# A change to a kernel

A Trainium2 kernel in raw Bass. Each change is traced through the code before it is run; then its result is given, and at the end why.

## The inputs

From the reference program:

~~~python
D_MODEL = 2048
BATCH = 1
SEQ = 512
DEPTH = 2
DEC_BATCH = 8
DEC_SEQ = 8
PAST_LEN = 2048
PAGE_SIZE = 128
D_A = D_MODEL // 2
HD_A = 64
N_Q_A = D_A // HD_A
N_KV_A = 4
GROUP_A = N_Q_A // N_KV_A
WINDOW = 128
D_B = D_MODEL // 2
DK_B = 128
DV_B = 128
H_B = D_B // DV_B
D_QKV_B = 2 * H_B * DK_B + H_B * DV_B
DN_CONV = 4
DN_CHUNK = 64
D_C = D_MODEL
CF_CONV = 31
N_EVEN = (DEPTH + 1) // 2
N_ODD = DEPTH // 2
D_IN_EVEN = N_Q_A * HD_A + 2 * N_KV_A * HD_A + D_A + D_QKV_B + 2 * H_B + D_B
D_IN_ODD = 3 * D_C
EPS = 1e-6
kernel_name = 'hybrid_swa_gdn_conformer_step'
_drawn_inputs = setup_inputs
def setup_inputs(seed: int = 0) -> dict:
    key = jax.random.key(seed)
    ks = jax.random.split(key, 24)
    f32 = jnp.float32
    def nrm(k, shape, scale):
        return jax.random.normal(k, shape, f32) * scale
    buf = min(WINDOW, PAST_LEN)
    dt = jnp.exp(jax.random.uniform(ks[12], (N_EVEN, H_B), f32, math.log(1e-3), math.log(1e-1)))
    return {
        'x_prompt': nrm(ks[0], (BATCH, SEQ, D_MODEL), 1.0),
        'x_sample': nrm(ks[1], (DEC_BATCH, DEC_SEQ, D_MODEL), 1.0),
        'cache_win_k': nrm(ks[2], (N_EVEN, DEC_BATCH, buf, N_KV_A, HD_A), 1.0),
        'cache_win_v': nrm(ks[3], (N_EVEN, DEC_BATCH, buf, N_KV_A, HD_A), 1.0),
        'state_dn': nrm(ks[4], (N_EVEN, DEC_BATCH, H_B, DK_B, DV_B), 0.1),
        'state_dn_conv': nrm(ks[5], (N_EVEN, DEC_BATCH, DN_CONV - 1, D_QKV_B), 1.0),
        'state_cf_conv': nrm(ks[6], (N_ODD, DEC_BATCH, CF_CONV - 1, D_C), 1.0),
        'norm_gain': 1.0 + nrm(ks[7], (DEPTH, D_MODEL), 0.02),
        'w_in_even': nrm(ks[8], (N_EVEN, D_MODEL, D_IN_EVEN), D_MODEL ** -0.5),
        'w_out_even': nrm(ks[9], (N_EVEN, D_A + D_B, D_MODEL), (D_A + D_B) ** -0.5),
        'attn_sinks': nrm(ks[10], (N_EVEN, N_Q_A), 0.5),
        'dn_conv_w': nrm(ks[11], (N_EVEN, DN_CONV, D_QKV_B), DN_CONV ** -0.5),
        'dn_a_log': jnp.log(jax.random.uniform(ks[13], (N_EVEN, H_B), f32, 1.0, 16.0)),
        'dn_dt_bias': dt + jnp.log(-jnp.expm1(-dt)),
        'dn_norm_gain': 1.0 + nrm(ks[14], (N_EVEN, DV_B), 0.02),
        'w_in_odd': nrm(ks[15], (N_ODD, D_MODEL, D_IN_ODD), D_MODEL ** -0.5),
        'w_out_odd': nrm(ks[16], (N_ODD, D_C, D_MODEL), D_C ** -0.5),
        'cf_conv_w': nrm(ks[17], (N_ODD, CF_CONV, D_C), CF_CONV ** -0.5),
        'cf_conv_b': nrm(ks[18], (N_ODD, D_C), 0.02),
        'cf_ln_gain': 1.0 + nrm(ks[19], (N_ODD, D_C), 0.02),
        'cf_ln_bias': nrm(ks[20], (N_ODD, D_C), 0.02),
        'final_norm_gain': 1.0 + nrm(ks[21], (D_MODEL,), 0.02),
    }
def setup_inputs(seed=0):
    import zlib
    import numpy as np
    out = dict(_drawn_inputs(seed))
    spreads = {}
    factors = {'attn_sinks': 32.622,
     'dn_norm_gain': 7.064,
     'cf_conv_b': 4.439,
     'cf_ln_gain': 31.198,
     'cf_ln_bias': 30.246,
     'final_norm_gain': 7.609}
    for name, (base, spread) in spreads.items():
        noise = np.random.default_rng([zlib.crc32(name.encode()), seed]).standard_normal(out[name].shape)
        drawn = base * np.exp(spread * noise) if base else spread * noise
        out[name] = jnp.asarray(drawn.astype(out[name].dtype))
    for name, factor in factors.items():
        out[name] = (out[name] * factor).astype(out[name].dtype)
    return out
~~~

## The kernel

This version passes the check below. Parts that the changes do not touch are left out, as marked.

~~~python
from contextlib import ExitStack
import numpy as np
import concourse.bass as bass
from concourse import mybir
F32 = mybir.dt.float32
F32R = mybir.dt.float32r
ALU = mybir.AluOpType
ACT = mybir.ActivationFunctionType
AX_X = mybir.AxisListType.X
P = 128
D = 2048
KT = D // P
# ... lines 13 to 15 left out
NS = NB * NT
HP, HS = SEQ // 2, NS // 2
HALF = HP + HS
TOK = 2 * HALF
H = 8
W = 128
EPS = 1e-6
# ... lines 23 to 28 left out
N_HEAD, N_KV, N_Q, N_ZA = 1, 1 + 4 * H, 5 + 4 * H, 13 + 4 * H
# ... lines 30 to 32 left out
N_OUT1 = N_Z1 + KT
N_TILES = N_OUT1 + KT
C_ID, C_TRI, C_ONE = 0, 128, 256
# ... lines 36 to 46 left out
P_G0, P_G1, P_GF = 0, 16, 32
# ... lines 48 to 55 left out
N_PARAM = P_SINKS + 1
# ... lines 57 to 59 left out
    def at(self, name, it=0):
# ... lines 61 to 122 left out
def by_slot(order, after):
    plan, last = {}, 0
    for n in order:
        last = max(last, _at[after[n]])
# ... lines 127 to 148 left out
NORM_START, NORM_VG, NORM_LN, NORM_END = 0, 1, 3, 4
SUMS_START, SUMS_VG, SUMS_MEAN, SUMS_LN, SUMS_END = 1, 2, 4, 5, 6
# ... lines 151 to 156 stand in the diff
    return (c // 2) * HALF + (c % 2) * P
def hybrid_step(nc, x, wt, w_ab, const, param, dn_prev, state_in, k_cache, v_cache, cf_prev,
                y, win_k, win_v, dn_out, dnc_out, cf_out, cfs_out, swk_out, swv_out, sdn_out):
    x1_dram = nc.dram_tensor("x1_scratch", (KT, P, TOK), F32, kind="Internal").ap()
    g_dram = nc.dram_tensor("gate_rows", (H, SEQ), F32, kind="Internal").ap()
    with ExitStack() as ctx:
        def sb(name, shape, dt=F32):
            return ctx.enter_context(nc.sbuf_tensor(name, shape, dt))
        def sem(name):
            return ctx.enter_context(nc.semaphore(name))
        act_hi = sb("act_hi", [P, KT, TOK], F32R)
        act_lo = sb("act_lo", [P, KT, TOK], F32R)
        full = sb("full", [P, KT, TOK])
# ... lines 170 to 173 left out
        par = sb("par", [P, N_PARAM])
        small = sb("small", [P, 464])
        arena = sb("arena", [P, 12076])
        acc = ctx.enter_context(nc.psum_tensor("acc", [P, 2, 2, 512], F32))
        gp = ctx.enter_context(nc.psum_tensor("gp", [P, 4, 512], F32))
        ident, tri, ones = cst[:, C_ID:C_ID + P], cst[:, C_TRI:C_TRI + P], cst[:, C_ONE:C_ONE + P]
# ... lines 180 to 186 left out
        def bank4(lo, n=1):
# ... lines 188 to 227 left out
        on = fa[:, 3584:4096].rearrange("p (c t) -> p c t", t=P)
# ... lines 229 to 263 left out
        w_used = sem("w_used")
        acc_free = [sem("acc_free0"), sem("acc_free1")]
        ahi_done, alo_even, alo_odd = sem("ahi_done"), sem("alo_even"), sem("alo_odd")
        scaled, sq_used = sem("scaled"), sem("sq_used")
        sq_done, sq_summed = sem("sq_done"), sem("sq_summed")
        ones_set = sem("ones_set")
        norm_sum, var_ready, root = sem("norm_sum"), sem("var_ready"), sem("root")
        half_done, half_added = sem("half_done"), sem("half_added")
        root_wide, root_out = sem("root_wide"), sem("root_out")
# ... lines 273 to 285 left out
        gated, halved = sem("gated"), sem("halved")
# ... lines 287 to 304 left out
        fin_stored = sem("fin_stored")
# ... lines 306 to 350 left out
        sqb = [arena[:, 0:TOK], arena[:, TOK:2 * TOK]]
        res = [arena[:, 2 * TOK:3 * TOK], arena[:, 3 * TOK:4 * TOK]]
        ssq, rstd = arena[:, 4 * TOK:5 * TOK], arena[:, 5 * TOK:6 * TOK]
        rstd_ps = mean_ps = gp[:, 0:2, 0:HALF]
# ... lines 355 to 359 left out
        prod = [arena[:, o + 8 * TOK + i * SEQ:o + 8 * TOK + (i + 1) * SEQ] for i in range(3)]
        pacc = arena[:, o + 8 * TOK + 3 * SEQ:o + 8 * TOK + 4 * SEQ]
        c_odd = arena[:, o + 8 * TOK + 4 * SEQ:o + 8 * TOK + 4 * SEQ + NS]
        tg = [arena[:, 3 * TOK:4 * TOK], arena[:, o + TOK:o + 2 * TOK]]
        csum = ssq
        ms6, r6, one_col = tiny(6), tiny(6), tiny(1)
# ... lines 366 to 371 stand in the diff
        assert ZRING * TOK <= 6 * TOK + 2 * SEQ
        def acc_of(s):
# ... lines 374 to 379 stand in the diff
            return ap.unsqueeze(1).to_broadcast([ap.shape[0], g, ap.shape[1]])
        @block.sync
        def _(sp):
            def weights(n):
                for half in range(2):
                    sp.wait_ge(wlo_done, 2 * (n - N_HEAD) + half - 1)
                    sp.dma_start(w_raw[:, half, :], wt[n - N_HEAD, :, half * 1024:(half + 1) * 1024]) \
                        .then_inc(raw_in[half], 16)
            def first_weights(half):
                sp.dma_start(w_raw[:, half, :], wt[0, :, half * 1024:(half + 1) * 1024]).then_inc(raw_in[half], 16)
            first_weights(0)
            sp.dma_start(par[:, P_G0:P_G0 + KT], param[:, P_G0:P_G0 + KT]).then_inc(gain_in, 16)
            for i in range(8):
                sp.dma_start(full[:, 2 * i:2 * i + 2, :], x[2 * i:2 * i + 2].rearrange("k p t -> p k t")) \
                    .then_inc(x_in[i], 16)
                if i == 1:
                    sp.dma_start(wab, w_ab.rearrange("p (k c) -> p k c", c=32)).then_inc(wab_in, 16)
                if i == 2:
                    first_weights(1)
                if i == 4:
                    sp.dma_start(par[:, P_G1:N_PARAM], param[:, P_G1:N_PARAM]).then_inc(par_in, 16)
            sp.dma_start(ident, const[:, C_ID:C_ID + P]).then_inc(ident_in, 16)
            weights(N_HEAD + 1)
            sp.dma_start(cst[:, C_TRI:N_CONST], const[:, C_TRI:N_CONST]).then_inc(cst_in, 16)
            sp.dma_start(dnc[:, :, 1:9, :], dn_prev).then_inc(prev_in, 16)
            for n in range(N_HEAD + 2, N_Q):
                weights(n)
            def sampled_state(h):
                if h == 0:
                    sp.wait_ge(dve_h.sem, dve_h.at("y", H - 1))
                    sp.wait_ge(state_out, 16 * H)
                    sp.wait_ge(dnc_stored, 16)
# ... lines 412 to 422 left out
            for s in sdn_stored:
                sp.wait_ge(s, 16 * (H // 4))
            sp.wait_ge(ys_done, 1)
            sp.dma_start(kc, k_cache.rearrange("r p b t -> p r b t")).then_inc(kc_in, 16)
            sp.dma_start(vc, v_cache.rearrange("p (b d) -> p b d", b=NB)).then_inc(vc_in, 16)
            for n in range(N_ZA + 1, N_OUT0):
                weights(n)
            def out_section(n0, source):
                weights(n0)
                weights(n0 + 1)
                if n0 == N_OUT0:
                    sp.wait_ge(gated, 1)
                    sp.wait_ge(out_small, 16 * n_small)
                    sp.wait_ge(vnew_stored, 32)
                else:
                    sp.wait_ge(acc_free[0], N_VG // 2 + 1 + KT)
                    sp.wait_ge(x1_stored, 16 * X1_STORES)
                for j in range(2):
                    sp.dma_start(res[j], source[j]).then_inc(res_in[j], 16)
                for i in range(0, KT // 2 - 1):
                    for j in range(2):
                        weights(2 * i + (n0 + 2 + j))
                        sp.wait_ge(acc_free[1 - j], i + ((n0 + j) // 2 + 1))
                        sp.dma_start(res[j], source[2 * i + 2 + j]).then_inc(res_in[j], 16)
            out_section(N_OUT0, x)
            for i in range(0, KT // 2):
                for b in range(2):
                    weights(4 * i + (N_VG + 2 * b))
                    weights(4 * i + (N_VG + 2 * b + 1))
                    sp.wait_ge(u_free[b], i + 1)
                    sp.dma_start(u_s[b][:, :, 0:CP], cf_prev[2 * i + b]).then_inc(uprev_in[b], 16)
            for n in range(N_Z1, N_OUT1):
                weights(n)
            out_section(N_OUT1, x1_dram)
# ... lines 457 to 463 stand in the diff
        def _(pe):
            def proj(m, s, e, frees_act=False):
# ... lines 466 to 468 left out
                if e == 0 and not (isinstance(m, int) and m == 0):
                    pe.wait_ge(acc_free[s], m)
                for k in (2 * e, 2 * e + 1):
                    wk = slice(k * P, (k + 1) * P)
# ... lines 473 to 476 left out
                if e % 4 == 3:
                    ins.then_inc(w_used, 1)
# ... lines 479 to 483 left out
            def first_tile(n, turn):
                m, s = n // 2, n % 2
                pe.wait_ge(wlo_done, 4 * m + 2 * s)
                pe.wait_ge(acc_free[s], m)
                order = split_order(turn)
                for step in range(KT + LOW_LAG[turn]):
                    for low, pos in ((False, step), (True, step - LOW_LAG[turn])):
# ... lines 491 to 493 left out
                        wk = slice(k * P, (k + 1) * P)
                        if low:
                            pe.wait_ge((alo_even, alo_odd)[k % 2], LO_BASE[turn] + pos // 2 + 1)
                        else:
                            pe.wait_ge(ahi_done, HI_BASE[turn] + pos + 1)
                        for j, (w, a) in enumerate([(w_hi, act_lo)] if low else [(w_hi, act_hi), (w_lo, act_hi)]):
                            for i in range(2):
                                ins = pe.matmul(acc[:, s, i, 0:HALF], w[:, s, wk], a[:, k, i * HALF:(i + 1) * HALF],
                                                start=(not low and pos == 0 and j == 0), stop=(low and pos == KT - 1))
                ins.then_inc(w_used, 2)
            def sum_channels(source):
                for i in range(2):
# ... lines 506 to 530 stand in the diff
                    if a == 0 and k % 8 == 0:
                        pe.wait_ge(wlo_done, 2 * (n - N_HEAD) + k // 8 + 1)
                    if a == 0 and k == 0:
# ... lines 534 to 540 stand in the diff
                    if a == 0 and k == KT - 1:
                        ins.then_inc(half_done, 1)
                    for at, step in between:
                        if at == k:
                            step()
            def half_part(turn, n, a, low, between=()):
                m, s = n // 2, n % 2
                for k in range(KT):
                    wk = slice(k * P, (k + 1) * P)
                    if low:
# ... lines 551 to 553 left out
                        if a == 1 and k % 8 == 7:
                            ins.then_inc(w_used, 1)
                    else:
                        if a == 0 and k % 8 == 0:
                            pe.wait_ge(wlo_done, 2 * (n - N_HEAD) + k // 8 + 1)
                        if a == 0 and k == 0 and m:
                            pe.wait_ge(acc_free[s], m)
# ... lines 561 to 579 left out
            def start_tile():
                lag = LOW_LAG[0]
                for step in range(KT + lag):
                    if step < KT:
                        k = step
                        wk = slice(k * P, (k + 1) * P)
# ... lines 586 to 595 left out
                    if k >= 0:
                        wk = slice(k * P, (k + 1) * P)
                        pe.wait_ge((alo_even, alo_odd)[k % 2], k // 2 + 1)
                        for i in range(2):
                            ins = pe.matmul(acc[:, 1, i, 0:HALF], w_hi[:, 1, wk], act_lo[:, k, token_half(i)],
                                            start=False, stop=(k == KT - 1))
                    if step < KT and step % 4 == 3:
                        gate_columns(step // 4)
                ins.then_inc(w_used, 2)
# ... lines 605 to 615 stand in the diff
                pe.wait_ge(ab_out, 1)
                pe.wait_ge(cst_in, 16)
                for c in range(NC):
# ... lines 619 to 636 left out
            def head_step(it, kb, name):
# ... lines 638 to 660 left out
                    pe.wait_ge(dve_h.sem, dve_h.at("X" if l == FIRST else f"X{l - 1}", it))
# ... lines 662 to 688 left out
                    pe.wait_ge(dve_h.sem, dve_h.at("on", it))
# ... lines 690 to 703 left out
                elif name[0] == "u":
                    c = int(name[1])
                    pe.wait_ge(dve_h.sem, dve_h.at(f"X{LEVELS - 1}" if c == 0 else f"r{c}", it))
# ... lines 707 to 709 left out
            def head_unit(hp, it=None, kb=0):
                for ti in range(4):
                    for e in range(8):
                        proj(2 * hp + (1 + ti) // 2, (1 + ti) % 2, e)
                        if 8 * ti + e == 0 and not (isinstance(it, int) and it == 0):
# ... lines 715 to 717 left out
            for ti in (2, 3):
                for e in range(8):
# ... lines 720 to 726 stand in the diff
                head_unit(2 * i + 2, 2 * i + 1, 1)
                head_unit(2 * i + 3, 2 * i + 2, 0)
            head_unit(8, 7, 1)
            def samp_step(name, g=None):
                pair = lambda g: slice(2 * g, 2 * g + 2)
                col = lambda g: slice(g * P, (g + 1) * P)
                head_rows = [slice(i * NS, (i + 1) * NS) for i in range(2)]
# ... lines 734 to 903 left out
            def out_section(n0, turn):
# ... lines 905 to 908 left out
                norm = NORM_VG if turn == 1 else NORM_END
# ... lines 910 to 933 left out
            channel_sums(ssq, True, False)
            pe.wait_ge(ln_sq, KT)
            channel_sums(sqb[1], False, True).then_inc(norm_sum, 1)
            tile_of((N_Z1 + 6) // 2, (N_Z1 + 6) % 2)
            spread_roots(NORM_LN)
            for i in range((N_Z1 + 7) // 2, N_OUT1 // 2):
                tile_of(i, 0)
                tile_of(i, 1)
# ... lines 942 to 948 stand in the diff
                return act.activation(out, in_, ACT.Copy, scale=scale)
            def split_hi(m, s, half):
                act.wait_ge(raw_in[half], 32 * m + 16 * s)
                if not (isinstance(m, int) and m == 0):
                    act.wait_ge(w_used, 4 * m + (2 * s - 3 + half))
                hs_ = slice(half * 1024, (half + 1) * 1024)
                copy(w_hi[:, s, hs_], w_raw[:, half, :]).then_inc(whi_done, 1)
            def next_split(m, s, e):
                if e in (0, 4):
                    split_hi(m + s, 1 - s, e // 4)
            def tile_done(m, s):
                act.wait_ge(w_used, 4 * m + (2 * s + 2))
            def act_split(turn, first=0, last=KT):
                for k in split_order(turn)[first:last]:
# ... lines 963 to 965 left out
                    else:
                        act.wait_ge(gated, 2 if k == 7 else 1)
                    if e % 4 == 3:
                        act.wait_ge(w_used, 2 * (N_OUT0 if turn == 1 else N_OUT1) - 1 + half)
# ... lines 970 to 972 left out
            def half_split(turn, a, first, last):
                for k in range(first, last):
                    act.wait_ge(scaled, SCALED[turn] + KT * a + k + 1)
                    copy(act_hi[:, k, token_half(a)], full[:, k, token_half(a)]).then_inc(ahi_done, 1)
            def start_hi(k):
                act.wait_ge(x_in[k // 2], 16)
                copy(act_hi[:, k, :], full[:, k, :], par[:, P_G0 + k:P_G0 + k + 1]).then_inc(ahi_done, 1)
            def start_square(k):
                if k >= 8:
                    act.wait_ge(sq_used, k - 7)
                act.activation(sq_start[k % 8], full[:, k, :], ACT.Square).then_inc(sq_done, 1)
            split_hi(0, 1, 0)
            act.wait_ge(gain_in, 16)
            for k in range(KT):
                start_hi(k)
                if k == 6:
# ... lines 989 to 997 stand in the diff
            copy(halves(ab_t[:, SEQ:TOK]), gp[:, 2:4, HP:HALF]).then_inc(ab_copied, 1)
            def head_act(it, kb, name):
                if name in ("ksq", "qsq"):
                    act.wait_ge(pe_h.sem, pe_h.at("kv_tok", it))
                    bank, lo = (0, 0) if name == "ksq" else (3, 4)
                    for c in range(NC):
                        ins = act.activation(kq_sq[:, lo + c, :], gp[:, bank, c * P:(c + 1) * P], ACT.Square,
                                             accum_out=kqsum[:, lo + c:lo + c + 1])
# ... lines 1006 to 1034 left out
            def z_gate(hp):
                act.wait_ge(acc_free[0], 2 * hp + 3)
# ... lines 1037 to 1049 left out
            for ti in range(1, 4):
                for e in range(8):
                    next_split((1 + ti) // 2, (1 + ti) % 2, e)
                    if ti == 2 and e == 4:
                        act.wait_ge(prep, 1)
                        act.activation(sp_e, xm, ACT.Exp).then_inc(act_t.sem, 1)
                        act.activation(tb, ab_tok[:, :, 8:16], ACT.Tanh, scale=0.5)
# ... lines 1057 to 1063 stand in the diff
                        act.activation(gates[:, :, KEK:KEL + 1, :], gates[:, :, KEK:KEL + 1, :], ACT.Exp) \
                           .then_inc(prep_act, 1)
                    if e == 6:
# ... lines 1067 to 1092 left out
            def att_exp(u):
                c = (u // 2) % 4
                lo = 0 if c else P
# ... lines 1096 to 1169 left out
            act.wait_ge(acc_free[1 - n % 2], (n - 1) // 2 + 1)
            act.activation(halves(za_t), acc_of(n % 2), ACT.Tanh, scale=0.5).then_inc(z_tanh, 1)
            def out_section(n0, turn):
                def post(j, jp, first=False):
                    if isinstance(j, int):
                        act.wait_ge(acc_free[(n0 + j) % 2], (n0 + j) // 2 + 1)
                    if not first:
                        act.wait_ge(sq_summed, SUM_BASE[turn] + j - 1)
                    act.activation(sqb[jp], full[:, j, :], ACT.Square).then_inc(sq_done, 1)
# ... lines 1179 to 1188 left out
                for i in range(0, KT // 2 - 2):
                    for b in range(2):
                        n = n0 + 3 + b
                        for half in range(2):
                            split_hi(i + (n + 1) // 2, (n + 1) % 2, half)
                        act.wait_ge(acc_free[1 - b], i + ((n0 + 2 + b) // 2 + 1))
                        post(2 * i + 2 + b, b)
                post_half(n0, turn, KT - 2, 0)
                post_half(n0, turn, KT - 1, 0)
            def post_half(n0, turn, j, a):
                if a == 0:
                    act.wait_ge(half_added, 2 * (turn // 2) + j - (KT - 3))
# ... lines 1201 to 1207 stand in the diff
            out_section(N_OUT0, 1)
            half_split(2, 0, 0, 4)
            post_half(N_OUT0, 1, KT - 2, 1)
            split_hi(N_VG // 2, N_VG % 2, 0)
            half_split(2, 0, 4, 8)
            split_hi(N_VG // 2, N_VG % 2, 1)
            half_split(2, 0, 8, 12)
            split_hi((N_VG + 1) // 2, (N_VG + 1) % 2, 0)
# ... lines 1216 to 1219 left out
            def gate(m, s, j, b, first=False):
                act.wait_ge(w_used, 4 * m + (2 * s + 2))
                if not first:
                    act.wait_ge(acc_free[0], j + N_VG // 2)
                act.activation(halves(tg[b]), acc_of(s), ACT.Sigmoid).then_inc(acc_free[1], 1)
            def taps(j, b, part):
                act.wait_ge(acc_free[0], j + (N_VG // 2 + 2))
# ... lines 1227 to 1260 left out
            def affine(k):
# ... lines 1262 to 1267 left out
                act.activation(sqb[k % 2], full[:, k, :], ACT.Tanh).then_inc(ln_tanh, 1)
            for t in range(KT + 1):
# ... lines 1270 to 1281 left out
                for k in LN_SQ.get(t, ()):
# ... lines 1283 to 1285 left out
                    act.activation(sqb[k % 2], full[:, k, :], ACT.Square).then_inc(ln_sq, 1)
# ... lines 1287 to 1295 left out
            out_section(N_OUT1, 3)
            post_half(N_OUT1, 3, KT - 2, 1)
# ... lines 1298 to 1304 stand in the diff
            def order(ins):
                dve_t.inc(ins)
            def fence():
                dve.wait_ge(dve_t.sem, dve_t.now())
            def tt(out, a, b, op):
                return dve.tensor_tensor(out, a, b, op)
            def stt(out, a, scalar, b, op0, op1):
                return dve.scalar_tensor_tensor(out=out, in0=a, scalar=scalar, in1=b, op0=op0, op1=op1)
            def ts(out, a, s0_, s1_=None, op0=ALU.mult, op1=None):
                if s1_ is None:
                    return dve.tensor_scalar(out, a, s0_, None, op0)
                return dve.tensor_scalar(out, a, s0_, s1_, op0, op1)
# ... lines 1317 to 1327 left out
            def token_norm(norm, sums):
                dve.wait_ge(norm_sum, sums)
                sums_ps = gp[:, 0, HALF:HALF + 6] if norm == NORM_START else gp[:, 3, 0:6]
                ts(ms6, sums_ps, 1.0 / D, EPS, MUL, ADD).then_inc(var_ready, 1)
                dve.wait_ge(root, norm + 1)
# ... lines 1333 to 1345 stand in the diff
                tt(act_lo[:, k, th], full[:, k, th], act_hi[:, k, th].bitcast(F32), SUB).then_inc(alo_even, 1)
            def start_lo(k):
                dve.wait_ge(ahi_done, k + 1)
                stt(act_lo[:, k, :], full[:, k, :], par[:, P_G0 + k:P_G0 + k + 1], act_hi[:, k, :].bitcast(F32), MUL,
# ... lines 1350 to 1362 left out
            tt(wab, wab, per_row(par[:, P_G0:P_G0 + KT], 32), MUL).then_inc(wab_scaled, 1)
# ... lines 1364 to 1382 left out
            def scaled_gates():
# ... lines 1384 to 1423 left out
            def gate_inputs():
# ... lines 1425 to 1434 left out
            def gate_scalars():
# ... lines 1436 to 1443 left out
            def gate_factors():
# ... lines 1445 to 1455 left out
            def gate_minus():
# ... lines 1457 to 1511 left out
            def head_dve(it, kb, name):
# ... lines 1513 to 1544 left out
                    dve.wait_ge(dve_h.sem, dve_h.at("mc", it))
# ... lines 1546 to 1557 left out
                elif name[0] == "X":
# ... lines 1559 to 1561 left out
                    if l < LEVELS - 1:
                        part = half_blocks(x_d.rearrange("p c t -> p (c t)"), l, 0)
                        ins = tt(part, part, half_blocks(gp[:, 2, 0:NC * HP2], l, 0), SUB)
                        if l not in IN_BLOCKS:
                            b_ = 1 << l
                            for h_ in diagonal:
                                part = xt[h_, :, h_][:, :, b_:2 * b_]
# ... lines 1569 to 1603 left out
                else:
                    pe_at("o_chan")
                    dve.wait_ge(z_put, it + 1)
                    dst = halves(full[:, 8 + it, :])[:, :, 0:HP]
                    ins = stt(dst, gp[:, 0, :].rearrange("p (a t) -> p a t", a=2), dng, dst, MUL, MUL)
                ins.then_inc(dve_h.sem, 1)
            def head_unit(hp, it=None, kb=0, convs=True):
                for ti in range(0 if hp else 1, 4):
                    for e in range(8):
# ... lines 1613 to 1627 left out
                                evacuate_kv(ti - 1)
                        if convs and ti and 2 <= e <= 5:
                            conv_tap(hp, 1 - kb, ti - 1, e - 2)
# ... lines 1631 to 1637 stand in the diff
                head_unit(2 * i + 2, 2 * i + 1, 1)
                head_unit(2 * i + 3, 2 * i + 2, 0)
            head_unit(8, 7, 1, convs=False)
            head_dve(H - 1, 1, "y")
            def samp_dve_step(name):
# ... lines 1643 to 1645 left out
                wide = lambda s_: by_pair(2)[:, :, s_ * NS:(s_ + 1) * NS]
# ... lines 1647 to 1708 left out
            def samp_out():
                dve.wait_ge(samp_pe, SPE["o_chan"])
                for a_ in range(2):
                    dst = full[:, 8:16, a_ * HALF + HP:(a_ + 1) * HALF]
# ... lines 1713 to 1715 left out
            def att_bias(u):
                r, c, jj = u // 8, (u // 2) % 4, u % 2
                lo = 0 if c else P
# ... lines 1719 to 1733 left out
            def att_probs(u):
                lo = 0 if (u // 2) % 4 else P
# ... lines 1736 to 1742 left out
            def za_product(i):
                n = N_ZA + i
                dve.wait_ge(z_tanh, H + i + 1)
                order(stt(halves(za_t), halves(za_t), 1.0, acc_of(n % 2), ADD, MUL))
                dve.wait_ge(attn_out, 8 * (i // 4 + 1))
                fence()
                dst = halves(full[:, i, :])[:, :, 0:HP]
                stt(dst, halves(za_t)[:, :, 0:HP], 0.5, dst, MUL, MUL)
                dve.tensor_copy(zs_samp[:, i], halves(za_t)[:, :, HP:HALF]).then_inc(acc_free[n % 2], 1)
# ... lines 1752 to 1784 left out
            def gate_samples(first, last):
                for a_ in range(2):
                    dst = full[:, first:last, a_ * HALF + HP:(a_ + 1) * HALF]
                    ins = stt(dst, zs_samp[:, first:last, a_, :], 0.5, dst, MUL, MUL)
                return ins
            own = lambda n_: dve.wait_ge(sa_dve, SAD[n_])
            for t in range(16):
                n = N_Q + t
                for e in range(8):
# ... lines 1794 to 1812 left out
                    if e == 4 and t > 8:
                        za_product(t - 9)
                        if t == 15:
                            own("out1")
                            for n_ in (N_ZA + 5, N_ZA + 6):
                                dve.wait_ge(acc_free[n_ % 2], n_ // 2 + 1)
                            gate_samples(0, 7).then_inc(gated, 1)
                    next_split(n // 2, n % 2, e)
            for pos in range(0, 11, 2):
# ... lines 1822 to 1830 stand in the diff
                    dve.wait_ge(res_in[jp], 16 * rnd + (16 if turn == 1 else 16 + 8 * KT))
                    tt(halves(full[:, j, :]), acc_of(s), halves(res[jp]), ADD).then_inc(acc_free[s], 1)
                for k in split_order(turn)[12 if turn == 1 else 10::2]:
                    act_lo_even(turn, k)
                for half in range(2):
                    split_lo((n0 + 1) // 2, (n0 + 1) % 2, half)
# ... lines 1837 to 1843 left out
                for i in range(0, KT // 2 - 2):
                    for b in range(2):
                        n = n0 + 3 + b
                        add_residual(i + (n - 1) // 2, (n - 1) % 2, 2 * i + 2 + b, b, i + 1)
                        for half in range(2):
                            split_lo(i + (n + 1) // 2, (n + 1) % 2, half)
# ... lines 1850 to 1862 stand in the diff
            half_roots(NORM_VG, 0)
            dve.wait_ge(x1_stored, 16 * KT)
            dve.wait_ge(root_out, NORM_VG + 1)
# ... lines 1866 to 1884 left out
            dve.wait_ge(root_out, NORM_VG + 2)
# ... lines 1886 to 1903 left out
            def conv_taps(j, b, rnd, taps):
                for k in taps:
                    wk = cfw[:, j, k:k + 1]
# ... lines 1907 to 2019 left out
        def _(pool):
# ... lines 2021 to 2024 left out
            def tt(out, a, b, op=ALU.mult):
                return pool.tensor_tensor(out, a, b, op)
# ... lines 2027 to 2031 left out
            def act_lo_odd(turn):
                for pos, k in list(enumerate(split_order(turn)))[1::2]:
                    pool.wait_ge(ahi_done, HI_BASE[turn] + pos + 1)
# ... lines 2035 to 2037 left out
            pool.memset(mhalf[:, 0:8], -0.5).then_inc(acc_free[0], 1)
            pool.memset(mhalf[:, 8:16], -0.5).then_inc(w_used, 2)
            order(pool.memset(eps_p2, EPS * P * P))
            def inverse_root(norm, cols=slice(0, 6)):
                pool.wait_ge(var_ready, norm + 1)
                tt(r6[:, cols], ms6[:, cols], mh[:, cols], ALU.pow).then_inc(root, 1)
            def half_lo_odd(turn, a, first, last):
                th = token_half(a)
                for k in range(first, last, 2):
# ... lines 2047 to 2053 stand in the diff
            fence()
            inverse_root(NORM_START)
            order(pool.memset(cin_p[:, 0:3], 0.0))
# ... lines 2057 to 2059 left out
            dnw = par[:, P_DNW:P_DNW + 12 * H].rearrange("p (h t) -> p h t", h=H)
# ... lines 2061 to 2069 left out
            def take_last(hp, j):
                m, s = 2 * hp + (1 + j) // 2, (1 + j) % 2
                pool.wait_ge(acc_free[s], m + 1)
# ... lines 2073 to 2075 left out
            def head_pool(it, name):
                own = lambda n: pool.wait_ge(pool_h.sem, pool_h.at(n, it))
                dv = lambda n: pool.wait_ge(dve_h.sem, dve_h.at(n, it))
# ... lines 2079 to 2097 left out
                    ins = tt(bp, bn, nrm[:, 0:4])
                elif name == "B":
                    dv("Mt")
# ... lines 2101 to 2107 stand in the diff
                    ins = tt(mtl[l % 2], mt, per_group(cst[:, lo:lo + P], 4))
                elif name == "f1":
                    own("qnrm")
# ... lines 2111 to 2232 left out
            pool.wait_ge(acc_free[(N_Q + 7) % 2], (N_Q + 7) // 2 + 1)
# ... lines 2234 to 2242 left out
            def out_section(turn):
                act_lo_odd(turn)
                base, summed = SQ_BASE[turn], SUM_BASE[turn]
                for j in range(2):
                    pool.wait_ge(sq_done, base + j + 1)
                    if j == 0:
                        pool.tensor_copy(ssq, sqb[0]).then_inc(sq_summed, 1)
                    else:
                        pool.wait_ge(sq_summed, summed + 1)
                        tt(ssq, ssq, sqb[1], ALU.add).then_inc(sq_summed, 1)
                for i in range(0, KT // 2 - 2):
                    for b in range(2):
                        pool.wait_ge(sq_done, 2 * i + (base + 3 + b))
                        pool.wait_ge(sq_summed, 2 * i + (summed + 2 + b))
                        tt(ssq, ssq, sqb[b], ALU.add).then_inc(sq_summed, 1)
# ... lines 2258 to 2262 left out
                inverse_root(NORM_VG if turn == 1 else NORM_END, slice(0, 3))
                if turn == 1:
                    half_lo_odd(2, 0, 1, 3)
# ... lines 2266 to 2272 stand in the diff
            out_section(1)
            def conv_tile(j, b, rnd):
                pool.wait_ge(acc_free[0], j + (N_VG // 2 + 2))
# ... lines 2276 to 2289 left out
            def sum_tile(j, source, ready):
                pool.wait_ge(ready, j + 1)
                if isinstance(j, int) and j == 0:
                    return pool.tensor_copy(csum, source).then_inc(c_summed, 1)
                pool.wait_ge(c_summed, j)
                tt(csum, csum, source, ALU.add).then_inc(c_summed, 1)
            conv_tile(0, 0, 0)
            conv_tile(1, 1, 0)
            pool.wait_ge(scaled, SCALED_END)
# ... lines 2299 to 2424 left out
~~~

## The check

Each version is built for the chip and then run in the instruction-level simulator with its race detector on. The run must end, and the outputs must be finite and agree with the reference within bounds. A version can fail by a data race, a semaphore race, a deadlock, NaN or inf, wrong values, a read of memory that it has not written, or a refusal by the build. The simulator fills memory that was never written with NaN and refuses most reads of bytes that still belong to an earlier tile.

## Change 1, to the kernel above

~~~diff
--- before.py
+++ after.py
@@ -151,6 +151,7 @@
 SCALED = (0, 0, 0)
 SCALED_END = 2 * KT
 X1_STORES = KT + 2
+LAST_SPLIT = 320
 def split_order(turn):
     return [*range(6), *range(8, KT), 6, 7] if turn == 1 else list(range(KT))
 def blk(c):
@@ -366,6 +367,8 @@
         r6_wide = arena[:, 4 * TOK:4 * TOK + 6 * P].rearrange("p (c t) -> p c t", t=P)
         NORM_CHUNKS = [a * HALF + o_ for a in range(2) for o_ in (0, P, HALF - P)]
         HALF_CHUNKS = (range(0, 3), range(3, 6))
+        LAST_NORM_CHUNKS = [0, P, LAST_SPLIT - P, LAST_SPLIT, TOK - P]
+        LAST_CHUNKS = (range(0, 3), range(3, 5))
         r6_half = [arena[:, i * TOK:i * TOK + 3 * P].rearrange("p (c t) -> p c t", t=P) for i in (5, 4)]
         HALF_ROOTS = [r6_half[0][:, c, :] for c in range(3)] + [r6_half[1][:, c, :] for c in range(3)]
         zring = [arena[:, o + (2 + i) * TOK:o + (3 + i) * TOK] for i in range(ZRING)]
@@ -374,6 +377,10 @@
             return acc[:, s, :, 0:HALF]
         def token_half(a):
             return slice(a * HALF, (a + 1) * HALF)
+        def part(a, last):
+            return (slice(0, LAST_SPLIT), slice(LAST_SPLIT, TOK))[a] if last else token_half(a)
+        def part_width(a, last):
+            return (LAST_SPLIT, TOK - LAST_SPLIT)[a] if last else HALF
         def per_row(ap, n):
             return ap.unsqueeze(2).to_broadcast([ap.shape[0], ap.shape[1], n])
         def per_group(ap, g):
@@ -457,7 +464,7 @@
             for a, first, step in ((0, 0, 1), (1, 1, 2)):
                 for k in range(first, KT, step):
                     sp.wait_ge(scaled, SCALED_END + KT * a + k + 1)
-                    sp.dma_start(y[k][:, token_half(a)], full[:, k, token_half(a)]).then_inc(fin_stored, 16)
+                    sp.dma_start(y[k][:, part(a, True)], full[:, k, part(a, True)]).then_inc(fin_stored, 16)
             for s, v in finals:
                 sp.wait_ge(s, v)
         @block.tensor
@@ -506,25 +513,29 @@
                     ins = pe.matmul(gp[:, i, 0:HALF], ones, source[:, i * HALF:(i + 1) * HALF],
                                     start=True, stop=True)
                 ins.then_inc(norm_sum, 1)
-            def channel_sums(source, start, stop, chunks=range(6), sums=gp[:, 3, :]):
+            def channel_sums(source, start, stop, chunks=range(6), sums=gp[:, 3, :], last=False):
                 for c in chunks:
-                    lo = NORM_CHUNKS[c]
+                    lo = (LAST_NORM_CHUNKS if last else NORM_CHUNKS)[c]
                     ins = pe.matmul(sums[:, c:c + 1], source[:, lo:lo + P], one_col, start=(start and c == chunks[0]),
                                     stop=(stop and c == chunks[-1]))
                 return ins
             def spread_roots(norm, chunks=range(6)):
                 pe.wait_ge(root_wide, norm + 1)
+                last = norm >= NORM_END
                 for c in chunks:
-                    lo = NORM_CHUNKS[c]
+                    a = int(c >= 3)
+                    lo = (LAST_NORM_CHUNKS if last else NORM_CHUNKS)[c] - part(a, last).start
                     wide = r6_wide[:, c, :] if len(chunks) == 6 else HALF_ROOTS[c]
-                    ins = pe.matmul(gp[:, lo // HALF, lo % HALF:lo % HALF + P], wide, ident,
+                    ins = pe.matmul(gp[:, a, lo:lo + P], wide, ident,
                                     start=True, stop=True)
                 ins.then_inc(root_out, 1)
             def half_sums(turn, a):
                 pe.wait_ge(sq_summed, SUM_BASE[turn] + KT - 1 + a)
-                channel_sums(ssq, True, False, HALF_CHUNKS[a])
+                last = turn == 3
+                chunks = (LAST_CHUNKS if last else HALF_CHUNKS)[a]
+                channel_sums(ssq, True, False, chunks, last=last)
                 pe.wait_ge(sq_done, SQ_BASE[turn] + KT + 2 * a)
-                channel_sums(sqb[1], False, True, HALF_CHUNKS[a]).then_inc(norm_sum, 1)
+                channel_sums(sqb[1], False, True, chunks, last=last).then_inc(norm_sum, 1)
             def half_tile(n, a, between=()):
                 m, s = n // 2, n % 2
                 for k in range(KT):
@@ -534,7 +545,8 @@
                         pe.wait_ge(acc_free[s], m)
                     wk = slice(k * P, (k + 1) * P)
                     for j, (w, x_) in enumerate(((w_hi, act_hi), (w_hi, act_lo), (w_lo, act_hi))):
-                        ins = pe.matmul(acc[:, s, a, 0:HALF], w[:, s, wk], x_[:, k, token_half(a)],
+                        ins = pe.matmul(acc[:, s, a, 0:part_width(a, n >= N_OUT1)], w[:, s, wk],
+                                        x_[:, k, part(a, n >= N_OUT1)],
                                         start=(k == 0 and j == 0), stop=(k == KT - 1 and j == 2))
                     if a == 1 and k % 8 == 7:
                         ins.then_inc(w_used, 1)
@@ -605,11 +617,11 @@
             start_tile()
             for e in range(8):
                 proj(1, 0, e)
-                if e == 3:
+                if e == 4:
                     pe.wait_ge(ones_set, 1)
                     pe.wait_ge(sq_used, KT)
                     channel_sums(ssq_start, True, True, range(6), gp[:, 0, HALF:]).then_inc(norm_sum, 1)
-                if e == 5:
+                if e == 6:
                     pe.wait_ge(ident_in, 16)
                     spread_roots(NORM_START)
             def gates_by_token():
@@ -720,7 +732,7 @@
                     proj((1 + ti) // 2, (1 + ti) % 2, e)
                     if (ti, e) == (2, 2):
                         gates_by_token()
-                    if (ti, e) == (2, 7):
+                    if (ti, e) == (3, 1):
                         gate_sums()
             head_unit(1, 0, 0)
             for i in range(0, 3):
@@ -942,7 +954,7 @@
             tile_of(N_OUT1 // 2, 0, frees_act=True)
             out_section(N_OUT1, 3)
             half_sums(3, 1)
-            spread_roots(NORM_END + 1, HALF_CHUNKS[1])
+            spread_roots(NORM_END + 1, LAST_CHUNKS[1])
         @block.scalar
         def _(act):
             def copy(out, in_, scale=1.0):
@@ -989,9 +1001,10 @@
                     split_hi(0, 1, 1)
                 if k > 6:
                     start_square(k - 7)
-                if k in (13, 15):
-                    split_hi(1, 0, (k - 13) // 2)
-            for k in range(KT - 7, KT):
+            split_hi(1, 0, 0)
+            start_square(KT - 7)
+            split_hi(1, 0, 1)
+            for k in range(KT - 6, KT):
                 start_square(k)
             act.wait_ge(gate_cols, 1)
             copy(halves(ab_t[:, 0:SEQ]), gp[:, 2:4, 0:HP])
@@ -1057,7 +1070,7 @@
                         act.activation(ea, par[:, P_ALOG:P_ALOG + 8], ACT.Exp)
                         act.wait_ge(act_t.sem, 1)
                         act.activation(sp_e, sp_e, ACT.Ln, bias=1.0).then_inc(prep_act, 1)
-                    if ti == 3 and e == 2:
+                    if ti == 3 and e == 3:
                         act.wait_ge(prep, 3)
                         act.activation(egl_s, egl_s, ACT.Exp)
                         act.activation(gates[:, :, KEG, :], gates[:, :, KEG, :], ACT.Exp)
@@ -1201,7 +1214,7 @@
                     act.wait_ge(sq_summed, SUM_BASE[turn] + j - 1)
                 else:
                     act.wait_ge(acc_free[(n0 + j) % 2], (n0 + j) // 2 + 1)
-                th = token_half(a)
+                th = part(a, turn == 3)
                 act.activation(sqb[j % 2][:, th], full[:, j, th], ACT.Square).then_inc(sq_done, 1)
                 if turn == 1:
                     act.dma_start(x1_dram[j][:, th], full[:, j, th]).then_inc(x1_stored, 16)
@@ -1298,7 +1311,7 @@
             post_half(N_OUT1, 3, KT - 1, 1)
             for k in range(0, KT, 2):
                 act.wait_ge(scaled, SCALED_END + KT + k + 1)
-                act.dma_start(y[k][:, token_half(1)], full[:, k, token_half(1)]).then_inc(fin_stored, 16)
+                act.dma_start(y[k][:, part(1, True)], full[:, k, part(1, True)]).then_inc(fin_stored, 16)
             act.wait_ge(fin_stored, 32 * KT)
         @block.vector
         def _(dve):
@@ -1333,13 +1346,16 @@
                 dve.tensor_copy(r6_wide, per_row(r6, P)).then_inc(root_wide, 1)
             def half_variance(norm, sums, a):
                 dve.wait_ge(norm_sum, sums)
-                ts(ms6[:, 3 * a:3 * a + 3], gp[:, 3, 3 * a:3 * a + 3], 1.0 / D, EPS, MUL, ADD).then_inc(var_ready, 1)
+                n_ = len(LAST_CHUNKS[a]) if norm >= NORM_END else 3
+                ts(ms6[:, 3 * a:3 * a + n_], gp[:, 3, 3 * a:3 * a + n_], 1.0 / D, EPS, MUL, ADD).then_inc(var_ready, 1)
             def half_roots(norm, a):
                 dve.wait_ge(root, norm + 1)
-                dve.tensor_copy(r6_half[a], per_row(r6[:, 3 * a:3 * a + 3], P)).then_inc(root_wide, 1)
+                n_ = len(LAST_CHUNKS[a]) if norm >= NORM_END else 3
+                dve.tensor_copy(r6_half[a][:, 0:n_, :], per_row(r6[:, 3 * a:3 * a + n_], P)).then_inc(root_wide, 1)
             def half_scale(gain, a, k):
-                dst = full[:, k, token_half(a)]
-                stt(dst, dst, par[:, gain + k:gain + k + 1], rstd_ps[:, a, :], MUL, MUL).then_inc(scaled, 1)
+                last = gain == P_GF
+                dst = full[:, k, part(a, last)]
+                stt(dst, dst, par[:, gain + k:gain + k + 1], gp[:, a, 0:part_width(a, last)], MUL, MUL).then_inc(scaled, 1)
             def half_lo_even(turn, a, k):
                 th = token_half(a)
                 dve.wait_ge(ahi_done, HI_BASE[turn] + KT * a + k + 1)
@@ -1631,7 +1647,7 @@
                         if convs and ti and e == 7:
                             silu(hp, 1 - kb, ti - 1)
                         next_split(2 * hp + (1 + ti) // 2, (1 + ti) % 2, e)
-            GATE_STEPS = {(1, 1): scaled_gates, (2, 3): gate_inputs, (2, 6): gate_scalars, (3, 0): gate_factors, (3, 3): gate_minus}
+            GATE_STEPS = {(1, 1): scaled_gates, (2, 3): gate_inputs, (2, 6): gate_scalars, (3, 1): gate_factors, (3, 5): gate_minus}
             head_unit(0, kb=1)
             head_unit(1, 0, 0)
             for i in range(0, 3):
@@ -1822,9 +1838,10 @@
                 act_lo_even(1, split_order(1)[pos])
                 if pos == 4:
                     za_scale(7)
-            za_product(7)
-            dve.wait_ge(acc_free[(N_ZA + 7) % 2], (N_ZA + 7) // 2 + 1)
-            gate_samples(7, 8).then_inc(gated, 1)
+                if pos == 6:
+                    za_product(7)
+                    dve.wait_ge(acc_free[(N_ZA + 7) % 2], (N_ZA + 7) // 2 + 1)
+                    gate_samples(7, 8).then_inc(gated, 1)
             def out_section(n0, turn):
                 def add_residual(m, s, j, jp, rnd):
                     dve.wait_ge(w_used, 4 * m + (2 * s + 2))
@@ -1850,13 +1867,13 @@
                 add_half(n0, turn, KT - 2, 0)
                 add_half(n0, turn, KT - 1, 0)
             def add_half(n0, turn, j, a):
-                n, th = n0 + j, token_half(a)
+                n, th = n0 + j, part(a, turn == 3)
                 if a == 0:
                     dve.wait_ge(half_done, 2 * (turn // 2) + j - (KT - 3))
                     dve.wait_ge(res_in[j % 2], 8 * KT * (1 + turn // 2))
                 else:
                     dve.wait_ge(w_used, 2 * n + 2)
-                tt(full[:, j, th], acc[:, n % 2, a, 0:HALF], res[j % 2][:, th], ADD) \
+                tt(full[:, j, th], acc[:, n % 2, a, 0:part_width(a, turn == 3)], res[j % 2][:, th], ADD) \
                     .then_inc(half_added if a == 0 else acc_free[n % 2], 1)
             out_section(N_OUT0, 1)
             half_variance(NORM_VG, SUMS_VG, 0)
@@ -2047,7 +2064,7 @@
                     pool.wait_ge(ahi_done, HI_BASE[turn] + KT * a + k + 1)
                     tt(act_lo[:, k, th], full[:, k, th], act_hi[:, k, th].bitcast(F32), ALU.subtract).then_inc(alo_odd, 1)
             def sum_half(turn, a):
-                th = token_half(a)
+                th = part(a, turn == 3)
                 pool.wait_ge(sq_done, SQ_BASE[turn] + KT - 1 + 2 * a)
                 pool.wait_ge(sq_summed, SUM_BASE[turn] + KT - 2 + a)
                 tt(ssq[:, th], ssq[:, th], sqb[0][:, th], ALU.add).then_inc(sq_summed, 1)
@@ -2101,7 +2118,7 @@
                     ins = tt(mtl[0], mt, per_group(cst[:, C_BLK:C_BLK + P], 4))
                 elif name[0] == "L":
                     l = int(name[1])
-                    dv("Mt" if l == 3 else "mc")
+                    dv("Mt" if l == 3 else "X")
                     if l >= FIRST + 2:
                         pool.wait_ge(pe_h.sem, pe_h.at(f"a{l - 2}", it))
                     lo = C_LVL + (l - FIRST) * P
@@ -2266,7 +2283,7 @@
                 sum_half(turn, 1)
                 if turn == 1:
                     half_lo_odd(2, 0, 3, 11)
-                inverse_root(NORM_VG + 1 if turn == 1 else NORM_END + 1, slice(3, 6))
+                inverse_root(NORM_VG + 1 if turn == 1 else NORM_END + 1, slice(3, 6 if turn == 1 else 5))
                 if turn == 1:
                     half_lo_odd(2, 0, 11, KT)
                     half_lo_odd(2, 1, 1, KT)
~~~

### Trace

1. Hunks in order.
   - Constants: LAST_SPLIT=320, LAST_NORM_CHUNKS, LAST_CHUNKS, and helpers `part` and `part_width`.
   - Sync: final `y` stores use `part(a, True)`.
   - PE: `channel_sums`, `spread_roots`, `half_sums` and `half_tile` take the uneven split (gp banks 0, 1, 3; acc banks; norm_sum, root_out).
   - PE start: sums after e==4 instead of 3, roots after e==6 instead of 5. `gate_sums` moves from (2,7) to (3,1). The last spread uses LAST_CHUNKS[1].
   - ACT: `split_hi(1,0,*)` leaves the k loop; the gate Exp step moves from e 2 to 3; `post_half` and the `y` stores use `part`.
   - DVE: `half_variance`, `half_roots`, `half_scale` and `add_half` are adapted; gate_factors and gate_minus move; `za_product(7)` with `gate_samples(7, 8)` moves to pos==6.
   - Pool: `sum_half` is adapted; steps L wait for "X" instead of "mc"; the last inverse_root uses columns 3:5.

2. Numbers of the split. SEQ=512 and NS=64 give HP=256, HS=32, HALF=288, TOK=576. Part 0 is 0:320 and part 1 is 320:576, widths 320 and 256. LAST_NORM_CHUNKS is [0,128,192,320,448]. Chunks 0..2 cover 0:320, and chunks 3 and 4 cover 320:576 exactly. Every token has a sum.

3. Do the matmul shapes and banks fit? `acc[:, s, a, 0:part_width(...)]` is 320 or 256 fp32 in a 512-wide bank, fed by `x_[:, k, part(...)]` of equal width. `a` picks its own bank, so DVE reading a=0 in `add_half` after half_done and PE writing a=1 stay in different banks. `n >= N_OUT1` is false for the N_OUT0 tiles, which keep 288. `add_half` and `post_half` pick the same part by `turn == 3`. Shapes agree on both sides.

4. Are squares summed over bytes already written? In turn 3, `post_half` a=0 writes sqb[0][:,0:320] for j=14 and sqb[1][:,0:320] for j=15. `sum_half(3,0)` adds sqb[0][:,0:320] after sq_done base+15. `half_sums` reads ssq in 0:320 after sq_summed base+15, then sqb[1] after sq_done base+16. For a=1 the counts are 17 and 18, over 320:576. Columns 288:320 moved to the first half in every one of these functions. No chunk of half 0 reaches past 320 (192+128=320), so part 1's writers do not meet it.

5. Sums and roots. `channel_sums` starts at c==chunks[0] and stops at chunks[-1]: columns 0,1,2, then 3,4 of gp bank 3. The Trainium skill's PSUM page says `first_mm` clears bits and not data, so column 4 overwrites after column 3's start and columns 0..2 keep their values. DVE reads 3:5, Pool powers 3:5, and `half_roots` fills r6_half[1][:,0:2,:]. PE reads HALF_ROOTS[3] and [4], which are those two. r6_half[1] lies at arena 4*TOK, over ssq; its write follows root, which follows norm_sum of half 1, so the ssq reads are over. Column 5 is read by nobody.

6. Where do the spread roots land? Last: c=0,1,2 give lo 0,128,192 in bank 0; c=3,4 give 0,128 in bank 1. Earlier norms: c=3,4,5 give 288-288=0, 128 and 160, as the old `lo % HALF` did. Overlap 192:256 is written twice with start, the same root each time. `half_scale` reads gp[:,a,0:320] or 0:256, all written. P_GF=32 differs from P_G1=16, so the `gain == P_GF` test separates the norms. NORM_LN=3 is below NORM_END=4.

7. Does the name `part` get captured? `taps(j, b, part)` has it as a parameter, and `head_dve` assigns it locally; neither changes the outer name for `half_scale` or `add_half`.

8. Stores: sync sends a=0 for 16 k and a=1 for 8 odd k; ACT sends a=1 for 8 even k. Each waits for SCALED_END + KT*a + k + 1. That is 32 stores of 16, matching `32 * KT` = 512. The two column ranges tile y.

9. ACT start. The loop issues squares 0..8; then come split half 0, square 9, split half 1, squares 10..15. All 16 occur once. split_hi(1,0,half) asks w_used 1 or 2, met by Pool's memset increment of 2, and raw_in of 32 from the second weights. Half 0 now sits behind start_square(8), which asks sq_used 1, and half 1 behind square 9, which asks 2. A cycle would need the sq_used producer to await whi_done of those splits first. Those lines are left out; nothing printed shows it.

10. PE start. proj(1,0,4) now precedes norm_sum, so it needs weight half 1 before DVE's `token_norm` can pass. If DVE split half 1 after that norm, both would stop. The DVE order there is left out. Roots at e==6 add only proj 5, whose half-1 weights proj 4 needed already.

11. Gate steps. PE reaches (3,1) with weights split during ti=2 and with acc slot 0 evacuated during ti=2. DVE gate_factors at (3,1) can then meet gate_sums. ACT at (3,3) waits prep 3, whose DVE steps come no later than (3,1) as far as the names show. DVE's split at (3,4) needs ACT's split at (3,4), after (3,3), which is met. gate_minus at (3,5) follows ACT's Exp. The order closes in a line, with its bodies unseen.

12. za_product(7) at pos 6 comes after za_scale(7) at pos 4. It waits z_tanh H+8 and attn_out 16, and `gate_samples` still waits acc_free. The printed ACT tanh waits acc_free from product 6, already issued. The later act_lo_even calls touch k=10 and 12, not k=7. `gated` reaches 2 earlier, after the same writes, and ACT's k=7 split still waits for 2.

13. Pool L: does "X" loosen the order? PE waits "X" before level FIRST, and "X" likely comes later than "mc". The new wait is then stricter. Level 3 still asks only Mt, so the first level can proceed. A cycle needs DVE to await a later Pool step before X; none is printed.

14. Weighing. The split is carried through all its printed producers and consumers. The riskiest new access is the 320-wide read of gp bank 0 in `half_scale`, closed by chunk c=2 writing 192:320 before root_out. What remains is possible deadlock in steps 9, 10 and 13, resting on hidden lines. The forecast is that the run ends and agrees.

Verdict before the run: it passes the check (chance of passing: 80 in 100).

### Result

The version failed with a semaphore race.

~~~text
SemaphoreRace: PE (I-948) increments semaphore 128:w_used from 2 to 4 and is not ordered after Activation (I-16110)'s wait for it >= 1, which can be met by Pool (I-23460) (incremented it to 2) and also by this update: on hardware the wait may pass after either.
~~~

## Trying a fix

Activation's wait for w_used >= 1 matches `split_hi(1, 0, 0)`: 4*1 + (0 - 3 + 0) = 1. Pool's `memset(mhalf[:, 8:16], -0.5)` meets it with 2, but PE's `ins.then_inc(w_used, 2)`, likely the one closing `start_tile`, can meet it too. Before the change this split ran at k == 13, ahead of `start_hi(14)` and `start_hi(15)`, for whose ahi_done PE's tile likely waits, directly or through `start_lo`. So PE's increment followed that wait and Pool's increment, which also covered the half 1 wait for 2. Moving `split_hi(1, 0, 0)` behind the loop cut both orders. A repair can put Pool's increment before PE's again. A bare Activation wait at k == 13 does that for both halves and leaves the moved splits where the change put them.

~~~diff
--- before.py
+++ after.py
@@ -1002,4 +1002,6 @@
                 if k > 6:
                     start_square(k - 7)
+                if k == 13:
+                    act.wait_ge(w_used, 1)
             split_hi(1, 0, 0)
             start_square(KT - 7)
~~~

The new wait counts only Pool's increment and sits before `start_hi(14)`, so PE's update from 2 to 4 comes after the wait and after what it counted. The later waits for 1 and 2 count that same Pool increment, so they are covered as well. The version before the change waited for the same count at this point, so no new deadlock is expected. The chief risk is another fault in the moved gate steps or the uneven split, hidden by this early failure. Chance of passing: 77 in 100.

The patched version passed the check.

The run confirms that one wait ahead of `start_hi(14)` closes the race with both splits left behind the loop; it was not run on a chip. The patch cures the fault. It gives up only Activation's freedom to pass k = 13 before Pool's memset. That PE's increment depends on the last `start_hi` steps rests partly on left-out lines, as "likely" says. A wait by PE at the start of `start_tile` is another possible place. The hunks were not tested singly.

## Why change 1 failed

For a wait for at least a count, an increment that it did not count is safe when ordered after the wait, or after the increments that the wait counted; this is the race detector's rule. Before the change, the activations of k = 14 and 15 stood between the first wait and the low products of `start_tile`, and Pool's single step already covered the second wait's threshold.

A chip would likely not be harmed (not run): tile 2 is the first printed user of `w_hi[:, 0]`, `start_tile` reads `w_hi[:, 1]`, and `raw_in` guards the source, so either increment may admit the copy.

The trace in hindsight. Step 9 went wrong. It computed "w_used 1 or 2, met by Pool's memset increment of 2" and then looked only for a deadlock. It did not ask which other increment could meet the wait. The printed `ins.then_inc(w_used, 2)` at the end of `start_tile`, and its waits on `alo_even` and `alo_odd`, point to an increment that can come once `start_hi(15)` is done; the removed `if k in (13, 15)` shows that the first wait used to precede that.

Step 14 then listed only deadlock as remaining, from steps 9, 10 and 13. None of these is in the result, and the patched version, which keeps the new order of splits, squares, sums and roots, ran to its end. Step 10 also has a slip without effect: `spread_roots(NORM_START)` already followed `proj(1, 0, 5)`, so moving it to e == 6 adds proj 6 ahead of it, not proj 5. Proj 6 uses k=12 and 13, whose half-1 weights proj 4 already needed, so that conclusion stands. The counts in step 9 (squares 0 to 15 once each, `sq_used` 1 and 2) and in step 8 (512) recount correctly.

To carry over. When a wait moves later on its engine past an instruction that lets another engine increment the same semaphore, list every increment that could then satisfy its threshold, and check that each one the wait does not count is still ordered after the wait or after the increments that it counts.
